# A change to a kernel

A Trainium2 kernel in raw Bass for eight cores. Each change is traced through the code before it is run; then its result is given, and at the end why.

## The inputs

From the reference program:

~~~python
D_MODEL = 1024
BATCH = 8
SEQ = 4096
DEPTH = 2
N_MIXERS = 2
D_FF = 2816
NORM_EPS = 1e-6
GLA_HEADS = 4
GLA_DK = D_MODEL // 2
GLA_DV = D_MODEL
GLA_HEAD_K = GLA_DK // GLA_HEADS
GLA_HEAD_V = GLA_DV // GLA_HEADS
GLA_GATE_RANK = 16
GLA_TAU = 16.0
GLA_CHUNK = 64
GLA_IN = 2 * GLA_DK + 2 * GLA_DV + GLA_GATE_RANK
DIFF_HEADS = 8
DIFF_HEAD_DIM = D_MODEL // (2 * DIFF_HEADS)
DIFF_V_DIM = 2 * DIFF_HEAD_DIM
DIFF_IN = 3 * D_MODEL
Q_BLOCK = 128
kernel_name = "hybrid_gla_diffattn_macaron"
def setup_inputs(seed: int = 0) -> dict:
    key = jax.random.key(seed)
    ks = iter(jax.random.split(key, 64))
    def w(shape, fan_in):
        return jax.random.normal(next(ks), shape, jnp.float32) * (fan_in ** -0.5)
    def gain(n):
        return 1.0 + 0.02 * jax.random.normal(next(ks), (n,), jnp.float32)
    def small(shape, s):
        return s * jax.random.normal(next(ks), shape, jnp.float32)
    inp = {"x": jax.random.normal(next(ks), (BATCH, SEQ, D_MODEL), jnp.float32)}
    inp["l0_norm_ffn1"] = gain(D_MODEL)
    inp["l0_ffn1_w_in"] = w((D_MODEL, 2 * D_FF), D_MODEL)
    inp["l0_ffn1_w_down"] = w((D_FF, D_MODEL), D_FF)
    inp["l0_norm_mix"] = gain(D_MODEL)
    inp["l0_gla_w_in"] = w((D_MODEL, GLA_IN), D_MODEL)
    inp["l0_gla_w_gate2"] = w((GLA_GATE_RANK, GLA_DK), GLA_GATE_RANK)
    inp["l0_gla_b_gate2"] = small((GLA_DK,), 0.1)
    inp["l0_gla_norm_out"] = gain(GLA_HEAD_V)
    inp["l0_gla_w_out"] = w((GLA_DV, D_MODEL), GLA_DV)
    inp["l0_norm_ffn2"] = gain(D_MODEL)
    inp["l0_ffn2_w_in"] = w((D_MODEL, 2 * D_FF), D_MODEL)
    inp["l0_ffn2_w_down"] = w((D_FF, D_MODEL), D_FF)
    inp["l1_norm_ffn1"] = gain(D_MODEL)
    inp["l1_ffn1_w_in"] = w((D_MODEL, 2 * D_FF), D_MODEL)
    inp["l1_ffn1_w_down"] = w((D_FF, D_MODEL), D_FF)
    inp["l1_norm_mix"] = gain(D_MODEL)
    inp["l1_diff_w_in"] = w((D_MODEL, DIFF_IN), D_MODEL)
    inp["l1_diff_lambda_q1"] = small((DIFF_HEAD_DIM,), 0.1)
    inp["l1_diff_lambda_k1"] = small((DIFF_HEAD_DIM,), 0.1)
    inp["l1_diff_lambda_q2"] = small((DIFF_HEAD_DIM,), 0.1)
    inp["l1_diff_lambda_k2"] = small((DIFF_HEAD_DIM,), 0.1)
    inp["l1_diff_norm_out"] = gain(DIFF_V_DIM)
    inp["l1_diff_w_out"] = w((D_MODEL, D_MODEL), D_MODEL)
    inp["l1_norm_ffn2"] = gain(D_MODEL)
    inp["l1_ffn2_w_in"] = w((D_MODEL, 2 * D_FF), D_MODEL)
    inp["l1_ffn2_w_down"] = w((D_FF, D_MODEL), D_FF)
    inp["final_norm"] = gain(D_MODEL)
    return inp
~~~

## The kernel

This version passes the check below. Parts that the changes do not touch are left out, as marked.

~~~python
import numpy as np
import ml_dtypes
from collections import Counter
from contextlib import ExitStack
import concourse.bass as bass
import concourse.mybir as mybir
from concourse.bass_utils import run_bass_kernel_spmd
F32 = mybir.dt.float32
BF16 = mybir.dt.bfloat16
ALU = mybir.AluOpType
AF = mybir.ActivationFunctionType
D = 1024
# ... lines 13 to 16 left out
TT = 512
NS = TT // 128
NT = SEQ // TT
# ... lines 20 to 48 left out
class Tl:
    def __init__(self, name, dsem=None):
        self.name = name
        self.w = None
        self.r = []
        self.dsem = dsem
        self.dead = False
        self.wt = 0.0
        self.rt = 0.0
        self.weng = None
        self.qr = []
        self.qw = []
        self.open = False
    def idle(self):
        return not (self.qr or self.qw or self.open)
class K:
    def __init__(self, nc, stack, dry):
# ... lines 66 to 76 left out
        self.ninst = 0
        self.dcnt = {}
        self.live = []
        self.dfree = 0.0
        self.rows = False
        self.train = []
    def new_sem(self, name):
        self.nsem += 1
        if self.dry:
            return None
        return self.stack.enter_context(self.nc.semaphore(f"s_{name}_{self.nsem}"))
    def dsem(self, name):
        key = ("dma", name, self.nsem)
        self.semof[key] = self.new_sem("d" + name)
        self.dcnt[key] = 0
        return key
    def tile(self, name, dma=False):
        t = Tl(name)
        if dma:
            t.dsem = self.dsem(name)
        return t
    def view(self, name, lo, hi, dsem=None):
        t = Tl(name, dsem)
        t.lo, t.hi = lo, hi
        pend = {}
        for o in list(self.live):
            if o.lo < hi and lo < o.hi:
                if not o.idle():
                    raise RuntimeError(f"view {name} over {o.name} in use")
                for d in ([o.w] if o.w else []) + o.r:
                    if pend.get(d[0], 0) < d[1]:
                        pend[d[0]] = d[1]
                t.rt = max(t.rt, o.wt, o.rt)
                self.live.remove(o)
                o.dead = True
        t.r = list(pend.items())
        self.live.append(t)
        return t
    def area_idle(self, lo, hi):
        return all(o.idle() for o in self.live if o.lo < hi and lo < o.hi)
    def _deps(self, eng, reads, writes):
        deps = {}
        for t in list(reads) + list(writes):
            if t.dead:
                raise RuntimeError(f"use of retired view {t.name}")
        def add(d):
            if d is None:
                return
            key, c = d
            if deps.get(key, 0) < c:
                deps[key] = c
        for t in reads:
            add(t.w)
        for t in writes:
            add(t.w)
            for d in t.r:
                add(d)
        return deps
    def _wait(self, eng, deps):
        for key, c in deps.items():
            if eng.ordered and key[0] == eng.name:
                continue
            if eng.known.get(key, 0) >= c:
                continue
            if key[0] != "dma":
                src = self.engs[key[0]]
                if key == src.key and c > src.count:
                    raise RuntimeError(f"wait on unissued inc: {eng.name} waits {key} {c} > {src.count}")
            if not self.dry:
                eng.h.wait_ge(self.semof[key], c)
            self.nwaits += 1
            eng.known[key] = c
            if key[0] != "dma":
# ... lines 150 to 154 left out
    def op(self, eng, fn, reads=(), writes=(), inc=True, us=0.2, rows=False):
# ... lines 156 to 158 left out
        st = eng.t
        for t in reads:
            if t.wt > st:
                st = t.wt
        for t in writes:
            if t.rt > st:
                st = t.rt
            if t.wt > st and not (eng.ordered and t.weng is eng):
                st = t.wt
        eng.t = st + us
        eng.busy += us
        vis = eng.t + eng.lat
        for t in reads:
            if vis > t.rt:
                t.rt = vis
        for t in writes:
            t.wt = vis
# ... lines 176 to 193 left out
        if not self.dry:
            for t in reads:
                t.r.append(my)
# ... lines 197 to 199 left out
    def dma(self, q, dst, src, pairs, us, train=False):
        assert dst.dsem is not None
        srcs = [] if src is None else (list(src) if isinstance(src, (list, tuple)) else [src])
        st = max([q.t] + [s.wt for s in srcs] + [dst.wt, dst.rt])
        ahead = self.train[-IN_FLIGHT] if train and len(self.train) >= IN_FLIGHT else None
        if ahead is not None:
            st = max(st, ahead[0])
        q.t = st + (0.6 if q is self.pool else 0.35 if q is self.act else 0.1)
        self.dfree = max(self.dfree, q.t) + us
        land = self.dfree + (CAST_LAT if q is self.pool else DMA_LAT)
        for s in srcs:
            s.rt = max(s.rt, land)
        dst.wt = land
        dst.weng = None
        if train:
            self.train.append([land, None, q.t])
        if self.dry:
            return
        deps = self._deps(q, srcs, [dst])
        if ahead is not None and deps.get(ahead[1][0], 0) < ahead[1][1]:
            deps[ahead[1][0]] = ahead[1][1]
        self._wait(q, deps)
        sem = self.semof[dst.dsem]
        for o, i in pairs():
            q.h.dma_start(out=o, in_=i).then_inc(sem, 16)
            self.dcnt[dst.dsem] += 16
        my = (dst.dsem, self.dcnt[dst.dsem])
        for t in srcs:
            t.r.append(my)
        dst.w = my
        dst.r = []
        if train:
            self.train[-1][1] = my
# ... lines 233 to 236 left out
        self.eng, self.body, self.reads, self.writes = eng, body, reads, writes
        self.prio, self.seq, self.guard, self.bank = prio, seq, guard, bank
class Req:
    __slots__ = ("reads", "writes", "guard", "bank", "slots", "ctl", "alt")
    def __init__(self, reads=(), writes=(), guard=None, bank=False, slots=(), ctl=False, alt=None):
        self.reads, self.writes, self.guard = reads, writes, guard
        self.bank, self.slots, self.ctl, self.alt = bank, slots, ctl, alt
class Stream:
    def __init__(self, gen, prio, wait=0.0):
        self.gen, self.prio, self.wait = gen, prio, wait
# ... lines 247 to 256 left out
class Sched:
# ... lines 258 to 267 left out
    def post(self, eng, body, reads=(), writes=(), prio=5, guard=None, bank=False, lazy=None):
        self.seq += 1
        o = Op(eng, body, tuple(reads), tuple(writes), prio, self.seq, guard, bank, lazy)
        for t in o.reads:
            t.qr.append(o)
        for t in o.writes:
            t.qw.append(o)
        eng.ops.append(o)
        return o
    def hold(self, t):
        self.seq += 1
        o = Op(None, None, (), (t,), 0, self.seq, None, False, None)
        t.qw.append(o)
# ... lines 281 to 284 left out
    def op_ready(self, o):
# ... lines 286 to 295 left out
        for t in o.reads:
# ... lines 297 to 299 left out
            if t.wt > r:
                r = t.wt
        for t in o.writes:
# ... lines 303 to 308 left out
            if t.wt > r:
                r = t.wt
            if t.rt > r:
                r = t.rt
# ... lines 313 to 319 left out
    def req_ready(self, q):
# ... lines 321 to 329 left out
        for t in q.reads:
            if t.qw:
                return None
            if t.wt > r:
                r = t.wt
        for t in q.writes:
            if t.qw or t.qr or t.open:
                return None
            if t.rt > r:
                r = t.rt
            if t.wt > r and t.weng is not self.k.pe:
                r = t.wt
# ... lines 342 to 351 left out
    def best(self, e):
        cands = []
        for o in e.ops:
            r = self.op_ready(o)
            if r is not None:
                cands.append((r, o.prio, o.seq, o, None))
        if e is self.k.pe:
            for n, s in enumerate(self.streams):
# ... lines 360 to 362 left out
                if r is not None:
                    cands.append((r, s.prio, n, None, s))
                if s.req.alt is not None:
                    r = self.req_ready(s.req.alt)
                    if r is not None:
                        cands.append((r, LAST, n, None, s))
        if not cands:
            return None
        st = max(e.t, min(c[0] for c in cands))
        lim = st + 0.02
        cands = [c for c in cands if c[0] <= lim + (c[4].wait if c[4] and c[1] is not LAST else 0.0)]
        c = min(cands, key=lambda c: (c[1], c[0] + self.nudge(), c[2])) if len(cands) > 1 else cands[0]
        return max(st, c[0]), c
    def poll(self):
        again = True
        while again:
            again = False
            for s in list(self.streams):
# ... lines 381 to 386 left out
    def run(self):
        k = self.k
        while True:
# ... lines 390 to 397 left out
            _, e, (r, prio, n, o, s) = pick
# ... lines 399 to 419 left out
NKV = 6
# ... lines 421 to 431 left out
KVW = 512 + 4 * 130
# ... lines 433 to 438 left out
A_QT = 0
A_KV = A_QT + 8 * TT * 2
A_PT = A_KV + NKV * KVW * 2
# ... lines 442 to 452 left out
def ffn_slots(fi, part):
    b = fi * W_FFN
    return list(range(b, b + 22)) if part == "gu" else list(range(b + 22, b + 34))
def build_nc():
    wseq = program(None, None)[0]
    best = None
    for variant in range(24):
        nxt, t, _ = program(None, wseq, variant)
        if best is None or t < best[0]:
            best = (t, wseq, variant, nxt)
    _, _, variant, wseq = best
    for _ in range(2):
        nxt, t, _ = program(None, wseq, variant)
# ... lines 466 to 473 left out
def program(nc, wseq, variant=0):
# ... lines 475 to 477 left out
    PE, ACT, DVE, POOL, SP = k.pe, k.act, k.dve, k.pool, k.sp
    sc = Sched(k, variant)
    post = sc.post
# ... lines 481 to 487 left out
        def rearrange(self, p, **kw):
            return self
    fake = Fake()
    def din(name, shape, dt=F32):
        if dry:
            return fake
        return nc.dram_tensor(name, list(shape), dt, kind="ExternalInput").ap()
# ... lines 495 to 507 left out
    kvc = fake if dry else nc.dram_tensor("kvc", [8, NT, 128, KVW], BF16).ap()
    def sb(name, shape, dt):
        if dry:
            return fake
        return stack.enter_context(nc.sbuf_tensor("sb_" + name, list(shape), dt))
    ident = sb("ident", [128, 128], BF16); t_ident = k.tile("ident", dma=True)
    trib = sb("trib", [128, 128], BF16); t_trib = k.tile("trib", dma=True)
    mask = sb("mask", [128, 128], BF16); t_mask = k.tile("mask", dma=True)
    norms = sb("norms", [128, 7, KC], F32); t_norms = k.tile("norms", dma=True)
    wg2b = sb("wg2b", [17, GLA_DK], BF16); t_wg2b = k.tile("wg2b", dma=True)
    ggout = sb("ggout", [128, 256], F32); t_ggout = k.tile("ggout", dma=True)
    dgout = sb("dgout", [128, 128], F32); t_dgout = k.tile("dgout", dma=True)
    lams = sb("lams", [128, 8], F32); t_lams = k.tile("lams")
    gf = sb("gf", [128, D], F32); t_gf = k.tile("gf", dma=True)
    xt = sb("xt", [128, 2, NS, D], F32)
    t_xt = [[k.tile(f"xt{p}_{s}", dma=True) for s in range(NS)] for p in range(2)]
    hT = sb("hT", [128, 2, KC, TT], BF16)
    t_hT = [[k.tile(f"hT{p}_{s}") for s in range(NS)] for p in range(2)]
    wring = [sb(f"wring{i}", [128, SLOT], BF16) for i in range(NRING)]
    t_wring = [k.tile(f"wring{i}", dma=True) for i in range(NRING)]
# ... lines 528 to 532 left out
    xin = sb("xin", [128, D], F32); t_xin = k.tile("xin", dma=True)
# ... lines 534 to 538 left out
    t_ssq = [[k.tile(f"ssq{p}_{s}") for s in range(NS)] for p in range(2)]
    rstd = sb("rstd", [128, 2, NS], F32)
    t_rstd = [[k.tile(f"rstd{p}_{s}") for s in range(NS)] for p in range(2)]
# ... lines 542 to 545 left out
    t_dec = [[k.tile(f"dec{p}_{s}") for s in range(NS)] for p in range(2)]
    sml = [sb(f"sml{i}", [128, 32], F32) for i in range(2)]
    t_sml = [[k.tile(f"sml{i}_{j}") for j in range(3)] for i in range(2)]
# ... lines 549 to 553 left out
    def carve(p, lo, nbytes, dt, pattern=None, **kw):
        lo += p * WB
        ap = work[:, lo // 2:(lo + nbytes) // 2]
        if dt == F32:
            ap = ap.bitcast(F32)
        if pattern:
            ap = ap.rearrange(pattern, **kw)
        return ap
    def view(p, name, lo, hi, dsem=None):
        return k.view(name, p * WB + lo, p * WB + hi, dsem)
    def settled(p, lo, hi):
        return Req(guard=lambda: k.area_idle(p * WB + lo, p * WB + hi), ctl=True)
    psall = fake if dry else stack.enter_context(nc.psum_tensor("ps_all", [128, 8, 512], F32))
    bank = [psall[:, i, :] for i in range(8)]
    t_bank = [k.tile(f"bank{i}") for i in range(8)]
    def bank_bf(i):
        return bank[i].bitcast(BF16).rearrange("p (a b) -> p a b", a=KC)
    lock = {"own": None}
    ALL, LOW = tuple(range(8)), (0, 1)
    def pick_bank():
        bi, bt = None, 0.0
        for i in (ALL if lock["own"] is None else LOW):
# ... lines 576 to 578 left out
            v = t.rt if t.weng is PE else max(t.wt, t.rt)
# ... lines 580 to 582 left out
    def pick_group(most, until):
        c = []
        for i in (ALL if lock["own"] is None else LOW)[1:]:
            t = t_bank[i]
            if not (t.open or t.qr or t.qw):
                c.append((t.rt if t.weng is PE else max(t.wt, t.rt), i))
# ... lines 589 to 594 left out
        t_bank[b].open = True
    def closed(b):
        t_bank[b].open = False
    R_EPS_D, R_EPS_GLA, R_EPS_DIFF = D * EPS, 256 * EPS, 128 * EPS
    def load(dst, t, src, us, prio=5, q=None, after=()):
        post(q or SP, lambda: k.dma(q or SP, t, after, lambda: [(dst, src)], us), reads=after, writes=[t], prio=prio)
    def load_x(t, s, after=()):
        p = t % 2
        r0 = t * TT + s * 128
        post(SP, lambda: k.dma(SP, t_xt[p][s], after, lambda: [(xt[:, p, s, :], x_d[r0:r0 + 128, :])], 1.65),
# ... lines 605 to 617 left out
    def dve(fn, reads=(), writes=(), us=0.2, prio=5, guard=None):
        post(DVE, lambda: k.op(DVE, fn, reads, writes, us=us), reads, writes, prio, guard)
    def act_(fn, reads=(), writes=(), us=0.2, prio=5):
        post(ACT, lambda: k.op(ACT, fn, reads, writes, us=us), reads, writes, prio)
    def pool(fn, reads=(), writes=(), us=0.2, prio=5):
# ... lines 623 to 625 left out
    def scale_const(ap, t, v, us=0.3, prio=6):
# ... lines 627 to 660 left out
    def ring_load(key, i):
# ... lines 662 to 670 left out
        else:
# ... lines 672 to 686 left out
            ts = Tl(f"scr{sid}", wst_sem[i])
# ... lines 688 to 730 left out
        post(ACT, body, [t_xt[p][s]], [t_junk, t_ssq[p][s]], prio=4)
# ... lines 732 to 745 left out
        post(POOL, body, [t_ssq[p][s], t_cst], [t_ssq[p][s], t_rstd[p][s]], prio=1)
    def post_tr(src_fn, t_src, p, s, n_idx, hold):
        t_src = t_src if isinstance(t_src, list) else [t_src]
        def body(b):
            pt = bank_bf(b)
            for kc in range(KC):
                k.op(PE, lambda: nc.tensor.transpose(pt[:, kc, :], src_fn(kc), ident[:]),
                     reads=t_src + [t_ident], writes=[t_bank[b]], inc=(kc == KC - 1), us=MM128)
# ... lines 754 to 763 left out
        post(PE, body, t_src + [t_ident], (), prio=(0, 0), bank=True)
    def post_norm(p, s, n_idx, src=None):
        post_rstd(p, s)
        src, t_src = src or (xt[:, p, s, :], t_xt[p][s])
        hold = sc.hold(t_hT[p][s])
        def body():
            free = [i for i in range(NHB) if t_hb[i].idle()]
            i = min(free, key=lambda i: t_hb[i].rt)
            k.op(DVE, lambda: nc.vector.tensor_scalar(out=hb[i][:], in0=src,
                                                      scalar1=rstd[:, p, s:s + 1], scalar2=None, op0=ALU.mult),
                 reads=[t_rstd[p][s], t_src], writes=[t_hb[i]], us=0.76)
            post_tr(lambda kc: hb[i][:, kc * 128:(kc + 1) * 128], t_hb[i], p, s, n_idx, hold)
        post(DVE, body, [t_rstd[p][s], t_src], (), prio=3,
# ... lines 777 to 783 left out
    def early_norm(t, s):
        p = t % 2
        r0 = t * TT + s * 128
        post(SP, lambda: k.dma(SP, t_xin, None, lambda: [(xin[:], x_d[r0:r0 + 128, :])], 1.65),
             writes=[t_xin], prio=2)
        for of in range(2):
# ... lines 790 to 793 left out
            post(ACT, body, [t_xin], [t_junk, t_ssq[p][s]], prio=4)
        post_rstd(p, s)
        def body():
            free = [i for i in range(NHB) if t_hb[i].idle()]
            i = min(free, key=lambda i: t_hb[i].rt)
# ... lines 799 to 803 left out
        post(DVE, body, [t_rstd[p][s], t_xin], (), prio=3, guard=lambda: any(t.idle() for t in t_hb))
    def early_place(t):
        p = t % 2
        for s in range(NS):
# ... lines 808 to 810 left out
            post_tr(lambda kc, i=i: hb[i][:, kc * 128:(kc + 1) * 128], t_hb[i], p, s, 0, sc.hold(t_hT[p][s]))
        early[t] = True
    normed = Counter()
    out_sems = [[k.dsem(f"out{p}_{s}") for s in range(NS)] for p in range(2)]
    last_out = []
    def pipe_done(t, s, of, n_idx):
# ... lines 817 to 830 left out
        t_out = Tl(f"o{t}_{s}", out_sems[p][s])
        post(SP, lambda: k.dma(SP, t_out, t_xt[p][s], lambda: [(out_d[r0:r0 + 128, :], xt[:, p, s, :])], 1.65),
             reads=[t_xt[p][s]], writes=[t_out], prio=4)
        last_out.append(t_out)
        if t + 2 < NT:
            load_x(t + 2, s)
    def next_th():
        free = [i for i in range(NTH) if not t_th[i].open]
        return min(free, key=lambda i: (len(t_th[i].qr) + len(t_th[i].qw), t_th[i].rt))
    def ev_gate(b, lo=0, n=TT):
        q = next_th()
        tv = th[q][:, 0:n]
        act_(lambda: nc.scalar.activation(out=tv, in_=bank[b][:, lo:lo + n], func=AF.Tanh, scale=0.5),
             reads=[t_bank[b]], writes=[t_th[q], t_bank[b]], us=0.17 + n / 1200.0, prio=1)
        dve(lambda: nc.vector.scalar_tensor_tensor(out=tv, in0=tv, scalar=1.0, in1=bank[b][:, lo:lo + n],
# ... lines 846 to 849 left out
    def whole(t):
        return dict(lo=0, n=TT, area=t % 2, base=0, key=lambda sid: wkey(t, sid), ss=range(NS),
                    parts=((0, 256), (256, 128), (384, 128)))
    def half(t, g):
        tag = t + 200 if g == 0 else t
        return dict(lo=256 * g, n=256, area=(t + 1 - g) % 2, base=FFN_BYTES if g == 0 else 0,
                    key=lambda sid: (tag, sid), ss=(2 * g, 2 * g + 1),
                    parts=((256 * g, 128), (256 * g + 128, 128)))
    def ffn_gu(t, fi, f):
        p, lo0, n0, area, base = t % 2, f["lo"], f["n"], f["area"], f["base"]
        size = NHC * n0 * 2
        yield settled(area, base, base + size)
        act = f["act"] = carve(area, base, size, BF16, "p (c t) -> p c t", c=NHC)
        t_act = f["t_act"] = [view(area, f"act{c}", base + c * n0 * 2, base + (c + 1) * n0 * 2) for c in range(NHC)]
        slots = ffn_slots(fi, "gu")
        src = t_hT[p][lo0 // 128:(lo0 + n0) // 128]
        def mm(b, i, u, kc, lo, n):
            w = wring[i][:].rearrange("p (kc c) -> p kc c", kc=KC)
            k.op(PE, lambda: nc.tensor.matmul(bank[b][:, lo:lo + n], lhsT=w[:, kc, u * 128:(u + 1) * 128],
                                              rhs=hT[:, p, kc, lo:lo + n], start=(kc == 0), stop=(kc == KC - 1)),
                 reads=[t_wring[i]] + t_hT[p][lo // 128:(lo + n) // 128], writes=[t_bank[b]], inc=(kc == KC - 1),
# ... lines 871 to 885 left out
        bs = yield Req(reads=src[0:f["parts"][0][1] // 128], slots=(f["key"](slots[0]),), bank=4)
        for b in bs:
            opened(b)
        for lo, n in f["parts"]:
            for (c, u), b in zip(units, bs):
                key = f["key"](slots[c])
                yield Req(reads=t_hT[p][lo // 128:(lo + n) // 128], slots=(key,) if lo == lo0 else ())
                i = take(key)
                for kc in range(KC):
                    mm(b, i, u, kc, lo, n)
                if lo + n == lo0 + n0:
                    evict(c, u, b)
        for c, u in units[len(bs):]:
# ... lines 899 to 901 left out
            b = yield Req(reads=src, slots=(key,), bank=True)
            i = take(key)
            opened(b)
            for kc in range(4):
                mm(b, i, u, kc, lo0, n0)
            yield Req()
            for kc in range(4, 8):
                mm(b, i, u, kc, lo0, n0)
            evict(c, u, b)
    def ffn_down(t, fi, n_idx, f):
# ... lines 912 to 914 left out
        for of in range(2):
            for s in f["ss"]:
                b = None
                c0 = s * 128 - f["lo"]
# ... lines 919 to 944 left out
    def feat_unit(t, key, cc, b, kcs=range(KC)):
        p = t % 2
        i = take(key)
        w = wring[i][:].rearrange("p (kc c) -> p kc c", kc=KC)
        for kc in kcs:
            k.op(PE, lambda: nc.tensor.matmul(bank[b][:], lhsT=w[:, kc, cc * 128:(cc + 1) * 128],
                                              rhs=hT[:, p, kc, :], start=(kc == 0), stop=(kc == KC - 1)),
                 reads=[t_wring[i]] + t_hT[p], writes=[t_bank[b]], inc=(kc == KC - 1), us=MM512)
# ... lines 953 to 965 left out
    def tok_proj(t, sids, consumer, passes=None, ok=None):
        p = t % 2
        for hf, ss, tag in passes or [(hf, range(NS), None) for hf in range(2)]:
            keys = [wkey(t, sids[2 * hf + j]) if tag is None else (tag, sids[2 * hf + j]) for j in range(2)]
            for s in ss:
# ... lines 971 to 973 left out
                for kc in range(KC):
                    if kc == 4:
                        yield Req(slots=(keys[1],))
                    if kc % 4 == 0:
                        i = take(keys[kc // 4])
                    k.op(PE, lambda: nc.tensor.matmul(bank[b][:], lhsT=hT[:, p, kc, s * 128:(s + 1) * 128],
                                                      rhs=wring[i][:, (kc % 4) * 512:(kc % 4 + 1) * 512],
                                                      start=(kc == 0), stop=(kc == KC - 1)),
                         reads=[t_wring[i], t_hT[p][s]], writes=[t_bank[b]], inc=(kc == KC - 1), us=MM512)
                consumer(hf, s, b)
# ... lines 984 to 986 left out
    def out_proj(t, sids, n_idx, ok, gs=None):
        p = t % 2
        def cons(hf, s, b):
            dve(lambda: nc.vector.tensor_tensor(out=xt[:, p, s, hf * 512:(hf + 1) * 512], in0=bank[b][:],
                                                in1=xt[:, p, s, hf * 512:(hf + 1) * 512], op=ALU.add),
                reads=[t_bank[b], t_xt[p][s]], writes=[t_xt[p][s], t_bank[b]], us=0.69, prio=0)
            pipe_done(t, s, hf, n_idx)
        passes = None
        if gs:
            passes = [(hf, (2 * g, 2 * g + 1), t + 100 * g) for g in gs for hf in range(2)]
        yield from tok_proj(t, sids, cons, passes, ok)
    gst = {}
    def gate_pre(t):
# ... lines 1000 to 1002 left out
        sph = [carve(p, P + i * 1024, 1024, BF16) for i in range(NS)]
        t_sph = [view(p, f"sph{i}", P + i * 1024, P + (i + 1) * 1024) for i in range(NS)]
        spl = [carve(p, P + 4096 + i * 1024, 1024, BF16) for i in range(NS)]
        t_spl = [view(p, f"spl{i}", P + 4096 + i * 1024, P + 4096 + (i + 1) * 1024) for i in range(NS)]
        spf, t_spf = carve(p, P + 8192, 2048, F32), view(p, "spf", P + 8192, P + 10240)
        glr, t_glr = carve(p, P + 10240, 1024, BF16), view(p, "glr", P + 10240, P + 11264)
        g = gst[t] = dict(sph=sph, t_sph=t_sph, spl=spl, t_spl=t_spl, a=0, b=0, v=0, r=0, o=0, fin=0, tr=0)
        dve(lambda: nc.vector.memset(glr[0:17, :], 1.0), writes=[t_glr], us=0.55)
        key = wkey(t, W_GLA)
        for s in range(NS):
# ... lines 1013 to 1016 left out
            w = wring[i][:, 0:KC * GLA_R].rearrange("p (kc c) -> p kc c", kc=KC)
            for kc in range(KC):
                k.op(PE, lambda: nc.tensor.matmul(bank[b][0:16, 0:128], lhsT=w[:, kc, :], rhs=hT[:, p, kc, sl],
                                                  start=(kc == 0), stop=(kc == KC - 1)),
                     reads=[t_wring[i], t_hT[p][s]], writes=[t_bank[b]], inc=(kc == KC - 1), us=MM128)
# ... lines 1022 to 1029 left out
            def chain(s=s, b=b):
                act_(lambda: nc.scalar.activation(out=spf[:], in_=bank[b][:], func=AF.Exp, scale=-1.0),
                     reads=[t_bank[b]], writes=[t_spf, t_bank[b]], us=0.6, prio=1)
                act_(lambda: nc.scalar.activation(out=spf[:], in_=spf[:], func=AF.Ln, bias=cst[:, 5:6]),
# ... lines 1034 to 1040 left out
    def gate_sum(t, Eb, t_Eb, Ei, t_Ei):
        p = t % 2
        g = gst[t]
        for s in range(NS):
# ... lines 1045 to 1056 left out
            def exps(s=s, bT=bT, b=b):
                act_(lambda: nc.scalar.activation(out=Eb[:, :, s * 128:(s + 1) * 128], in_=bT, func=AF.Exp),
                     reads=[t_bank[b]], writes=t_Eb + [t_bank[b]], us=0.6, prio=1)
                act_(lambda: nc.scalar.activation(out=Ei[:, :, s * 128:(s + 1) * 128], in_=bT, func=AF.Exp,
# ... lines 1061 to 1066 left out
    def gla_proj(t):
# ... lines 1068 to 1070 left out
        Eb = carve(p, G_E, 8192, F32, "p (h t) -> p h t", h=4)
        t_Eb = [view(p, f"Eb{h}", G_E + h * 2048, G_E + (h + 1) * 2048) for h in range(4)]
        Ei = carve(p, G_E + 8192, 8192, F32, "p (h t) -> p h t", h=4)
        t_Ei = [view(p, f"Ei{h}", G_E + 8192 + h * 2048, G_E + 8192 + (h + 1) * 2048) for h in range(4)]
        sc.streams.append(Stream(gate_sum(t, Eb, t_Eb, Ei, t_Ei), (1, 2 + t)))
# ... lines 1076 to 1094 left out
        qd = carve(p, G_Q, 4096, BF16, "p (h t) -> p h t", h=4)
        t_qd = [view(p, f"qd{h}", G_Q + h * 1024, G_Q + (h + 1) * 1024) for h in range(4)]
        ki = carve(p, G_K, 4096, BF16, "p (h t) -> p h t", h=4)
# ... lines 1098 to 1103 left out
        g.update(qd=qd, t_qd=t_qd, ki=ki, t_ki=t_ki)
        sc.streams.append(Stream(gla_core(t), (1, 2 + t)))
        sc.streams.append(Stream(gla_fin(t), (1, 2 + t)))
        yield settled(p, G_E, G_E + 16384)
        vv = carve(p, G_E, 8192, BF16, "p (s c) -> p s c", s=NS)
        t_vv = [[view(p, f"vv{s}_{h}", G_E + s * 2048 + h * 1024, G_E + s * 2048 + (h + 1) * 1024) for h in range(2)]
                for s in range(NS)]
        sr = carve(p, G_E + 8192, 8192, BF16, "p (s c) -> p s c", s=NS)
        t_sr = [[view(p, f"sr{s}_{h}", G_E + 8192 + s * 2048 + h * 1024, G_E + 8192 + s * 2048 + (h + 1) * 1024)
                 for h in range(2)] for s in range(NS)]
        g.update(vv=vv, t_vv=t_vv, sr=sr, t_sr=t_sr)
        def v_cons(hf, s, b):
            g["v"] += 1
            dve(lambda: nc.vector.tensor_copy(out=vv[:, s, hf * 512:(hf + 1) * 512], in_=bank[b][:]),
                reads=[t_bank[b]], writes=[t_vv[s][hf], t_bank[b]], us=0.69, prio=0)
        def r_cons(hf, s, b):
            g["r"] += 1
            q = ev_gate(b)
            dve(lambda: nc.vector.tensor_tensor(
                out=sr[:, s, hf * 512:(hf + 1) * 512].rearrange("p (h c) -> p h c", h=2),
                in0=th[q][:].rearrange("p (h c) -> p h c", h=2),
                in1=ggout[:].unsqueeze(1).to_broadcast([128, 2, 256]), op=ALU.mult),
                reads=[t_th[q], t_ggout], writes=[t_sr[s][hf]], us=0.69, prio=3)
        yield from tok_proj(t, [W_GLA + 5 + j for j in range(4)], v_cons)
        yield from tok_proj(t, [W_GLA + 9 + j for j in range(4)], r_cons)
    def gla_core(t):
# ... lines 1130 to 1134 left out
        kt = [carve(p, C + i * 1024, 1024, BF16) for i in range(2)]
        t_kt = [view(p, f"kt{i}", C + i * 1024, C + (i + 1) * 1024) for i in range(2)]
        attm = [carve(p, C + 2048 + i * 1024, 1024, BF16, "p (h t) -> p h t", h=4) for i in range(2)]
        t_attm = [view(p, f"attm{i}", C + 2048 + i * 1024, C + 2048 + (i + 1) * 1024) for i in range(2)]
        g["osb"] = osb = [carve(p, C + 4096 + i * 2048, 2048, F32, "p (h v) -> p h v", h=2) for i in range(3)]
        g["t_osb"] = t_osb = [view(p, f"gosb{i}", C + 4096 + i * 2048, C + 4096 + (i + 1) * 2048) for i in range(3)]
        def S1(s):
# ... lines 1142 to 1158 left out
            act_(lambda: nc.scalar.copy(out=kt[am][:].rearrange("p (h d) -> p h d", h=4), in_=pt[:, 0:4, :]),
                 reads=[t_bank[b2]], writes=[t_kt[am], t_bank[b2]], us=0.59, prio=1)
        def S2(s):
            sl = slice(s * 128, (s + 1) * 128)
            am = s % 2
            for j in range(2):
# ... lines 1165 to 1178 left out
                def cp(o=osb[n % 3], to=t_osb[n % 3], b=b, ob=ob):
                    if lock["own"] is None:
                        act_(lambda: nc.scalar.copy(out=o[:], in_=ob), reads=[t_bank[b]], writes=[to, t_bank[b]],
# ... lines 1182 to 1211 left out
    def gla_fin(t):
        p = t % 2
        g = gst[t]
        for n in range(2 * NS):
# ... lines 1216 to 1218 left out
            def norm(s=s, j=j, osb=osb, to=to, m=gsm[n % 2], tm=t_gsm[n % 2]):
                for h in range(2):
                    def sq(h=h):
                        act_(lambda: nc.scalar.activation(out=junk[:, 0:256], in_=osb[:, h, :],
# ... lines 1223 to 1225 left out
                post(POOL, lambda: rstd_ops(m[:, 4:6], m[:, 0:2], R_EPS_GLA, 2, tm, tm, 0.71),
                     [tm, t_cst], [tm], prio=1)
                for h in range(2):
                    def fin(h=h):
                        o = sr[:, s, j * 512 + h * 256:j * 512 + (h + 1) * 256]
                        dve(lambda: nc.vector.scalar_tensor_tensor(out=o, in0=osb[:, h, :], scalar=m[:, 4 + h:5 + h],
                                                                   in1=o, op0=ALU.mult, op1=ALU.mult),
                            reads=[to, tm, t_sr[s][j]], writes=[t_sr[s][j]], us=0.45, prio=1)
                    fin()
            norm()
            g["fin"] += 1
            if j == 1:
                def tr(s=s):
                    hold = sc.hold(t_hT[p][s])
                    post_tr(lambda kc: sr[:, s, kc * 128:(kc + 1) * 128], t_sr[s], p, s, None, hold)
                tr()
                g["tr"] += 1
    kst_sem = [[k.dsem(f"kst{p}_{i}") for i in range(8)] for p in range(2)]
    vst_sem = [[[k.dsem(f"vst{p}_{i}_{h}") for h in range(4)] for i in range(2)] for p in range(2)]
    kv_sem = [[k.dsem(f"kv{p}_{i}") for i in range(NKV)] for p in range(2)]
    t_kc, t_vc = {}, {}
    ast = {}
    def diff_proj(t):
        p = t % 2
        yield settled(p, 0, ATT_BYTES)
        qT = carve(p, A_QT, 8 * TT * 2, BF16, "p (h t) -> p h t", h=8)
        t_qT = [view(p, f"qT{h}", A_QT + h * TT * 2, A_QT + (h + 1) * TT * 2) for h in range(8)]
        VB = 4 * 4 * 130 * 2
        vst = [carve(p, A_PT + i * VB, VB, BF16, "p (h s c) -> p h s c", h=4, s=4) for i in range(2)]
        vst_flat = [carve(p, A_PT + i * VB, VB, BF16, "p (h c) -> p h c", h=4) for i in range(2)]
        t_vst = [view(p, f"vst{i}", A_PT + i * VB, A_PT + (i + 1) * VB) for i in range(2)]
        kv = [carve(p, A_KV + i * KVW * 2, KVW * 2, BF16) for i in range(NKV)]
        t_kv = [view(p, f"kv{i}", A_KV + i * KVW * 2, A_KV + (i + 1) * KVW * 2, dsem=kv_sem[p][i])
# ... lines 1259 to 1265 stand in the diff
                if (h, b) not in t_kc or (h, b) not in t_vc:
                    break
                n = st["ld"] % NKV
                st["ld"] += 1
                def go(n=n, h=h, b=b):
                    k.dma(SP, t_kv[n], [t_kc[h, b], t_vc[h, b]], lambda: [(kv[n][:, :], kvc[h, b, :, :])], 1.1)
                post(SP, go, [t_kc[h, b], t_vc[h, b]], [t_kv[n]], prio=2)
        kv_issue()
        ast[t] = dict(qT=qT, t_qT=t_qT, kv=kv, t_kv=t_kv, its=its, st=st, kv_issue=kv_issue)
        for i in range(2):
# ... lines 1276 to 1287 stand in the diff
                        post(ACT, lambda: k.dma(ACT, tv, t_vst[hf],
                                               lambda: [(kvc[h, t, :, 512:KVW], vst_flat[hf][:, hh, :])], 0.7),
                             [t_vst[hf]], [tv], prio=2)
                    st_()
        def q_cons(c, b):
            st["q"] += 1
# ... lines 1294 to 1299 stand in the diff
            post(ACT, lambda: k.dma(ACT, tk, t_qT[c], lambda: [(kvc[c, t, :, 0:512], qT[:, c, :])], 0.7),
                 [t_qT[c]], [tk], prio=2)
            kv_issue()
        yield from tok_proj(t, [W_DIFF + 8 + j for j in range(4)], v_cons)
        yield from feat_proj(t, [W_DIFF + 4 + j for j in range(4)], k_cons)
        ast[t]["kids"] = Stream(attention(t), (1, 2))
        sc.streams.append(ast[t]["kids"])
        yield from feat_proj(t, [W_DIFF + j for j in range(4)], q_cons)
    def att_its(t):
        its = []
        for g in range(2):
            for h in range(8):
                u = []
                for b in range(t + 1):
                    if b < t:
                        prs = [(0, False), (2, False)]
                    else:
                        prs = [(0, True)] if g == 0 else [(0, False), (2, True)]
                    for n, (kb, dg) in enumerate(prs):
                        u.append(dict(g=g, h=h, b=b, kb=kb, diag=dg, kvf=(n == 0), kvl=(n == len(prs) - 1),
                                      first=False, last=False))
                u[0]["first"] = True
                u[-1]["last"] = True
                its += u
        return its
    def attention(t):
        p = t % 2
        a = ast[t]
        qT, t_qT, kv, t_kv, its, st = a["qT"], a["t_qT"], a["kv"], a["t_kv"], a["its"], a["st"]
        yield settled(p, A_PT, ATT_BYTES)
        yield Req(guard=lambda: lock["own"] is None and st["ld"] > 0 and st["q"] > 0, ctl=True)
        me = ("att", t)
        lock["own"] = me
        pT = [carve(p, A_PT + i * 2048, 2048, BF16, "p (m q) -> p m q", m=2) for i in range(3)]
        t_pT = [view(p, f"pT{i}", A_PT + i * 2048, A_PT + (i + 1) * 2048) for i in range(3)]
        osb = [carve(p, A_OSB + i * 2080, 2080, F32, "p (j m c) -> p j m c", j=2, m=2) for i in range(2)]
        t_osb = [view(p, f"osb{i}", A_OSB + i * 2080, A_OSB + (i + 1) * 2080) for i in range(2)]
        og = carve(p, A_OG, 4096, BF16, "p (j c) -> p j c", j=2)
# ... lines 1338 to 1342 left out
        def exps(n):
# ... lines 1344 to 1346 left out
            act_(lambda: nc.scalar.activation(out=pT[pi][:, :, 0:ncol], in_=psall[:, b0:b0 + 2, 0:ncol],
# ... lines 1348 to 1357 left out
            st["nqk"] = n + 1
        def qk(n):
# ... lines 1360 to 1364 left out
            for kk in range(2):
                for m in range(2):
# ... lines 1367 to 1369 left out
                    k.op(PE, lambda: nc.tensor.matmul(psall[:, b0 + m, kk * 256:kk * 256 + w], lhsT=lhs,
                                                      rhs=qT[m * 64:(m + 1) * 64, h, qs:qs + w],
                                                      start=True, stop=True),
                         reads=[t_kv[ki], t_qT[h]], writes=[t_bank[b0 + m]], inc=(kk == 1),
                         us=0.5 * w / 256 * MM256, rows=True)
        def qk_gen():
            n = 0
            for it in its:
                if it["kvf"]:
                    st["cur"] += 1
                it["kn"], it["ki"] = st["cur"], st["cur"] % NKV
            def ask(n, m, alt=None):
                its_ = its[n:n + m]
                b = 2 + 2 * (n % 2)
                return Req(reads=[t_kv[it["ki"]] for it in its_] + [t_qT[it["h"]] for it in its_],
                           writes=t_bank[b:b + 2] if len(its_) == 1 else t_bank[2:6],
                           guard=lambda: (st["npv"] >= n - 2 and its_[-1]["kn"] < st["ld"]
                                          and st["q"] > its_[-1]["h"]), alt=alt)
            while n < N:
# ... lines 1389 to 1393 left out
                if w == 2:
                    if st["npv"] >= n - 1:
                        exps(n + 1)
                    else:
                        late_exp.append(n + 1)
                n += w
        def pv_gen():
            un = -1
            for n in range(N):
                it = its[n]
                pi = n % 3
                if st["nqk"] <= n:
                    yield Req(guard=lambda: st["nqk"] > n, ctl=True)
                ki = it["ki"]
                yield Req(reads=[t_pT[pi], t_kv[ki]], writes=[t_bank[6], t_bank[7]])
                for kk in range(2):
                    for j in range(2):
# ... lines 1411 to 1417 left out
                        for m in range(2):
                            v = kv[ki][:, 512 + (it["kb"] + kk) * 130:512 + (it["kb"] + kk) * 130 + 129]
                            k.op(PE, lambda: nc.tensor.matmul(obv[j][:, m, 0:129], lhsT=pT[pi][:, m, c0:c0 + 128],
                                                              rhs=v, start=(it["first"] and kk == 0 and m == 0),
                                                              stop=(lastj and m == 1), skip_group_check=True),
                                 reads=[t_pT[pi], t_kv[ki]], writes=[t_bank[6 + j]], inc=(m == 1), us=MM128)
                st["npv"] = n + 1
                if late_exp and n + 1 >= late_exp[0] - 2:
                    exps(late_exp.pop())
                if it["kvl"]:
                    st["rel"] += 1
# ... lines 1429 to 1432 left out
            lock["own"] = None
        soon = (0, 0) if t < 3 else (4, 3)
        def fin(un):
# ... lines 1436 to 1449 left out
            post(DVE, small, [to, t_lams], [ts[0], ts[1]], prio=soon[1])
# ... lines 1451 to 1460 left out
            for j in range(2):
                def sq(j=j):
                    act_(lambda: nc.scalar.activation(out=junk[:, 0:128], in_=o[:, j, 0, 0:128], func=AF.Square,
# ... lines 1464 to 1466 left out
            post(POOL, lambda: rstd_ops(sm[:, 12:14], sm[:, 8:10], R_EPS_DIFF, 2, ts[2], ts[2], 0.71),
# ... lines 1468 to 1475 left out
            if h == 7:
                g = un // 8
                for j in range(2):
                    def tr(j=j):
                        hold = sc.hold(t_hT[p][2 * g + j])
                        post_tr(lambda kc: og[:, j, kc * 128:(kc + 1) * 128], t_og[j], p, 2 * g + j, None, hold)
                        st["tr"] += 1
                    tr()
# ... lines 1484 to 1488 left out
    def mark(t, name):
        marks.append((t, name, k.pe.t))
# ... lines 1491 to 1497 left out
    def tile_gen(t):
# ... lines 1499 to 1503 left out
        sc.streams.append(Stream(gate_pre(t), (1, 2 + t)))
# ... lines 1505 to 1508 left out
        yield from out_proj(t, [W_GLA + 13 + j for j in range(4)], 2, lambda s: gst[t]["tr"] > s)
# ... lines 1510 to 1518 left out
        if t == NT - 1:
            sc.streams.append(Stream(tail_gen(t, 0), (2, t + 2)))
# ... lines 1521 to 1525 left out
        yield from out_proj(t, [W_DIFF + 12 + j for j in range(4)], 5, lambda s: ast[t]["st"]["tr"] > s,
# ... lines 1527 to 1531 left out
        if t + 2 < NT:
            for s in range(2, NS):
                early_norm(t + 2, s)
            sc.streams.append(Stream(early_place(t + 2), (1, 2)))
# ... lines 1536 to 1539 left out
    def tail_gen(t, g):
        f = half(t, g)
        yield from out_proj(t, [W_DIFF + 12 + j for j in range(4)], 5, lambda s: ast[t]["st"]["tr"] > s, (g,))
# ... lines 1543 to 1546 left out
    def start(t):
        s = Stream(tile_gen(t), (2, t))
        main[t] = s
        sc.streams.append(s)
# ... lines 1551 to 1574 left out
def pack_weights(f):
# ... lines 1576 to 1589 left out
        for of in range(2):
            for j in range(6):
                rows(i * W_FFN + 22 + of * 6 + j, wd[j * 512:min(DFF, (j + 1) * 512), of * 512:(of + 1) * 512])
    def halves(sid, a):
        for hf in range(2):
            for j in range(2):
                rows(sid + 2 * hf + j, a[j * 512:(j + 1) * 512, hf * 512:(hf + 1) * 512])
# ... lines 1597 to 1609 left out
def make_in_maps(inputs, n_cores=8):
# ... lines 1611 to 1624 left out
    for ci in range(n_cores):
        m = dict(shared)
        m["x"] = np.ascontiguousarray(x[ci])
        maps.append(m)
    return maps
def kernel(**inputs):
    nc = build_nc()
    in_maps = make_in_maps(inputs, 8)
    res = run_bass_kernel_spmd(nc, in_maps, core_ids=list(range(8)))
    return np.stack([np.asarray(r["out"], dtype=np.float32) for r in res.results], axis=0)
~~~

## The check

Each version is built for the chip and then run in the instruction-level simulator with its race detector on. The run must end, and the outputs must be finite and agree with the reference within bounds. A version can fail by a data race, a semaphore race, a deadlock, NaN or inf, wrong values, a read of memory that it has not written, or a refusal by the build. The simulator fills memory that was never written with NaN and refuses most reads of bytes that still belong to an earlier tile. The race detector takes semaphore waits and drains, with what follows from them, as order. Queue order serves between TensorE's matmuls and transposes, except in the row-tile case below; on another engine it does not order a compute instruction's write after an earlier compute instruction's read, whatever the distance. It also counts as data races, when nothing orders them, two engines on one PSUM bank and 32-partition quadrant, reads included; two matmuls from different row tiles of one tiling mode into one bank and quadrant; and two Pool instructions in which different Q7 cores both read or both write the same 16 partitions, the cores being counted from each operand's start partition. A wait on an engine's compute instruction covers its earlier compute instructions. Most reads of SBUF or PSUM bytes last written under another tensor's name are refused, padding included.

## Change 1, to the kernel above

~~~diff
--- before.py
+++ after.py
@@ -1259,7 +1259,9 @@
                 for i in range(NKV)]
         its = att_its(t)
         blks = [(it["h"], it["b"]) for it in its if it["kvf"]]
-        st = {"ld": 0, "rel": 0, "nqk": 0, "npv": 0, "cur": -1, "q": 0, "tr": 0}
+        own = NKV if t == 0 else 0
+        kvall = carve(p, A_KV, NKV * KVW * 2, BF16, "p (n w) -> p n w", n=NKV)
+        st = {"ld": own, "rel": 0, "nqk": 0, "npv": 0, "cur": -1, "q": 0, "tr": 0}
         def kv_issue():
             while st["ld"] < len(blks) and st["ld"] < st["rel"] + NKV:
                 h, b = blks[st["ld"]]
@@ -1276,12 +1278,21 @@
             def ones(i=i):
                 dve(lambda: nc.vector.memset(vst[i][:, :, :, 128:130], 1.0), writes=[t_vst[i]], us=0.2)
             ones()
+        if own:
+            dve(lambda: nc.vector.memset(kvall[:, :, 512:KVW].rearrange("p n (s c) -> p n s c", s=4)[:, :, :, 128:130],
+                                         1.0), writes=t_kv, us=0.2)
         def v_cons(hf, s, b):
-            act_(lambda: nc.scalar.copy(out=vst[hf][:, :, s, 0:128],
-                                        in_=bank[b].rearrange("p (h c) -> p h c", h=4)),
-                 reads=[t_bank[b]], writes=[t_vst[hf], t_bank[b]], us=0.59, prio=1)
+            n = min(4, max(0, own - 4 * hf))
+            src = bank[b].rearrange("p (h c) -> p h c", h=4)
+            if n:
+                act_(lambda: nc.scalar.copy(out=kvall[:, 4 * hf:4 * hf + n, 512 + s * 130:512 + s * 130 + 128],
+                                            in_=src[:, 0:n, :]),
+                     reads=[t_bank[b]], writes=t_kv[4 * hf:4 * hf + n] + [t_bank[b]], us=0.17 + n * 0.105, prio=1)
+            if n < 4:
+                act_(lambda: nc.scalar.copy(out=vst[hf][:, n:4, s, 0:128], in_=src[:, n:4, :]),
+                     reads=[t_bank[b]], writes=[t_vst[hf], t_bank[b]], us=0.17 + (4 - n) * 0.105, prio=1)
             if s == NS - 1:
-                for hh in range(4):
+                for hh in range(n, 4):
                     def st_(hh=hh):
                         h = hf * 4 + hh
                         tv = t_vc[h, t] = Tl(f"vc{h}_{t}", vst_sem[p][hf][hh])
@@ -1294,6 +1305,13 @@
             dve(lambda: nc.vector.tensor_copy(out=qT[:, c, :], in_=bank[b][:]),
                 reads=[t_bank[b]], writes=[t_qT[c], t_bank[b]], us=0.69, prio=0)
         def k_cons(c, b):
+            if c < own:
+                act_(lambda: nc.scalar.copy(out=kvall[:, c, 0:512], in_=bank[b][:]),
+                     reads=[t_bank[b]], writes=[t_kv[c], t_bank[b]], us=0.59, prio=1)
+                tk = t_kc[c, t] = t_vc[c, t] = Tl(f"kc{c}_{t}", kst_sem[p][c])
+                post(ACT, lambda: k.dma(ACT, tk, t_kv[c], lambda: [(kvc[c, t, :, :], kvall[:, c, :])], 1.1),
+                     [t_kv[c]], [tk], prio=2)
+                return
             act_(lambda: nc.scalar.copy(out=qT[:, c, :], in_=bank[b][:]),
                  reads=[t_bank[b]], writes=[t_qT[c], t_bank[b]], us=0.59, prio=1)
             tk = t_kc[c, t] = Tl(f"kc{c}_{t}", kst_sem[p][c])
~~~

### Trace

1. The diff, hunk by hunk.
- Hunk 1: adds `own = NKV if t == 0 else 0` (6 for tile 0) and `kvall`, a bf16 carve [128, 6, 1032] over `A_KV`. `st["ld"]` starts at `own`.
- Hunk 2a: for tile 0, a VectorE memset of 1.0 into columns 128:130 of each 130-wide V block of all six slots, `writes=t_kv`.
- Hunk 2b: `v_cons` copies `n` heads from the bank into `kvall`, the other `4 - n` into `vst[hf]`. V stores run for `hh in range(n, 4)`.
- Hunk 3: `k_cons` for `c < own` copies K into `kvall[:, c, 0:512]`, posts one ScalarE-queue DMA of the whole slot to `kvc[c, t]` on `kst_sem[p][c]`, sets `t_kc` and `t_vc` to that one `Tl`, and returns before `kv_issue()`.

2. Tiles 1 to 7. `own = 0` gives `n = min(4, max(0, -4*hf)) = 0`. The copy becomes `vst[hf][:, 0:4, s, 0:128]` from `src[:, 0:4, :]`, and `range(0, 4)` stores all heads. `c < 0` never holds. Only the `us` estimate moves, 0.17 + 0.42 = 0.59, the old figure.

3. Layout. `KVW = 512 + 4*130 = 1032` elements, 2064 bytes. `kv[i]` starts at `A_KV + i*2064`; `kvall[:, i, :]` starts at the same byte. Both are slices of `work`, so no new tensor name appears and no space is added. `t_kv[i]` covers exactly those bytes.

4. Slot mapping for tile 0. `att_its(0)`: g = 0 gives one item per head (`prs = [(0, True)]`), g = 1 gives two per head with `kvf` on the first. So `blks` = (0,0) to (7,0), then (0,0) to (7,0) again, 16 blocks. In `qk_gen`, `ki = cur % NKV`: blocks 0 to 5 are heads 0 to 5 in slots 0 to 5. Does the direct write put head h in slot h? With hf = 0, n = 4: slots 0:4 take bank heads 0:4, global heads 0 to 3. With hf = 1, n = min(4, 6 - 4) = 2: slots 4:6 take `src[:, 0:2, :]`, heads 4 and 5. Heads 6 and 7 go to `vst[1][:, 2:4, s, 0:128]` and are stored with hh = 2, 3, h = 6, 7. K of head c lands in slot c. The mapping holds.

5. Inner layout. `pv_gen` reads `kv[ki][:, 512 + (kb+kk)*130 : ... + 129]`. The new copy writes `512 + s*130 : 512 + s*130 + 128`: 512:640 for s = 0, 902:1030 for s = 3. The memset writes 640:642, 770:772, 900:902, 1030:1032. With K in 0:512, all 1032 columns of slots 0 to 5 are written, so the whole-slot store reads no unwritten byte. Column 128 of each block holds the 1.0 that the 129-wide read needs.

6. Operand legality. The memset pattern is [128, 6, 4, 2] with steps 1032, 130, 1, inside one partition row; the old memset on `vst` was also four-dimensional, but the point rests on the Trainium skill, "SBUF — State Buffer": an operand is a start address with step and count pairs in a 4-D layout, a step of 32768 elements being too large for the 16-bit field. The step 1032 fits. The copies read fp32 PSUM on ScalarE and write bf16 SBUF at even byte offsets. The store is bf16 to bf16, so no cast is asked of the ScalarE queue.

7. Ordering of writes into `t_kv`. Memset (VectorE) then copy (ScalarE): `_deps` does `add(t.w)` for each written tile, so the copy waits on the memset's count. The views inherit earlier users through `t.r = list(pend.items())`, which the memset, as first writer, waits on. Posting order is memset, four V copies, K copy, store; the queue tests in `op_ready` that keep this order are left out. Same-engine pairs: `_wait` skips only when `eng.ordered`, whose setting is left out; the V and K copies touch disjoint columns anyway. The two copies for hf = 1 read one bank from one engine and both list `t_bank[b]` as written, so no second engine shares it.

8. The store's read. `k.dma(ACT, tk, t_kv[c], ...)` takes `t_kv[c].w`, the K copy, as a dependency. That wait on ScalarE covers the earlier V copies, which in turn waited on the memset. `dst.dsem` is `kst_sem[0][c]`, used once for tile 0 per head, value 16; tile 2 brings it to 32. `vst_sem[0][0][*]` and `vst_sem[0][1][0:2]` are skipped, and since `dcnt` counts at issue, later values stay consistent.

9. Can slot 0 be reloaded while its store is in flight? Block 6 (head 6) loads into `n = 6 % 6 = 0`. `dma` appends `my` to `t.r` of each source, so `t_kv[0].r` holds (`kst_sem[0][0]`, 16). The SP load writes `t_kv[0]`, and `_deps` adds every `t.r` entry: the store and the QK and PV matmuls. TensorE reads between do not clear `r`. The store is posted during `k_cons`, ahead of the load, and sits in `qr` until it runs. This suspicion closes at `for t in srcs: t.r.append(my)`.

10. Progress. `kv_issue` needs `ld < rel + 6`; with ld = 6, rel = 0 nothing issues, so the call dropped for c < 6 would have done nothing. After head 0's PV, `rel` = 1 and block 6 can issue; the lines after `st["rel"] += 1` (1429 to 1432) are left out. A call there is needed by every tile, since 16 or more blocks pass through 6 slots. Blocks 6, 7 find `t_kc` and `t_vc` from the old path. Blocks 8 to 13 reload heads 0 to 5 into slots 2, 3, 4, 5, 0, 1 from `kvc[h, 0]`, with sources `[tk, tk]`; the dependency map merges the duplicate into one wait for 16. Block 15 goes to slot 3. In `post`, the duplicate enters `qr` twice; its removal is left out, and `qr` of `tk` gates only later writers, of which there are none.

11. Early guards. `st["ld"] > 0` now holds at once, but `attention` starts only after all `k_cons` calls, and still needs `settled(p, A_PT, ATT_BYTES)` and `st["q"] > 0`. `ask` reads `t_kv[ki]`, and `req_ready` returns None while `t.qw` holds a pending copy. The matmul then waits on `t_kv[ki].w`, the K copy. `vst[0]` for tile 0 gets only its memset, runs, and goes idle.

12. `qT[:, c]` for c < 6 is now first written by `q_cons` on VectorE, which carries the view's inherited waits, before QK reads it under `st["q"] > h`.

13. Later tiles. Tile 1 may load (h, 0) only once `t_kc` has the key; the load reads `tk`, posted after the store with `qw` pending, and waits on its 16. The DRAM bytes match the old layout: K 0:512, V and ones 512:1032.

14. Weighing. No fault follows from the printed lines. The riskiest new access is the reload of slot 0 over the in-flight store, closed in step 9. The forecast is a pass.

Verdict before the run: it passes the check (chance of passing: 85 in 100).

### Result

The version failed with a data race.

~~~text
RaceCondition: Single-core race (core 0)
WRITE(sb_work) without proper synchronization with prior op READ(sb_work) that updates s_dvst0_1_2_98 to 16, but this WRITE only waited on s_dvst0_1_2_98 >= 0. The prior op is SDMA packets on HWDGE queue of Activation (qActDynamicHW) engines 0,1,2,3,4,5,6,7,8,9,10,11,12,13,14,15 (#0 on engine 0).
Prior Instruction I-8391 : ACT DMACopy out=[dt.bfloat16@kvc_set+6341120:[[1032, 128], [1, 520]]] in=[dt.bfloat16@sb_work_set+13408:[[34976, 128], [1, 520]]] queue=qActDynamicHW mode=Copy oob_is_err=True cce_op=AluOpType.bypass single_packet=False ant_dge_precooked=True  update:S[s_dvst0_1_2_98]+=16
Current Instruction I-8571 : DVE TensorCopy out=[dt.float32@sb_work_set+6680:[[17488, 128], [130, 4], [1, 129]]] in=[dt.float32@ps_all_set+3072:[[4096, 128], [256, 4], [1, 129]]]  update:S[s_dve0_3]++1
~~~

## Trying a fix

The prior op is the ACT store of head 6, reading `vst[1]` at byte 26816; the current op is a DVE copy into `osb[0]`, bytes 26720 to 28800, with no wait on that store. `vst[1]` spans 24736 to 28896. In `attention`, `pT[2]` (24672 to 26720) overlaps it first; `self.live.remove(o)` then drops the whole view, so `osb[0]` and `osb[1]` inherit nothing from it. Previously head 0's load waited for its K store, whose ring writes follow the earlier V-store reads; PE and DVE followed. `own = NKV` removes that load. A repair must keep dependencies on the bytes a new view leaves uncovered. Doing so in `view` also mends `pT[1]` and the `kv` slots, whose 2064-byte bounds can cut older views.

~~~diff
--- before.py
+++ after.py
@@ -110,4 +110,11 @@
                 self.live.remove(o)
                 o.dead = True
+                for a, b in ((o.lo, lo), (hi, o.hi)):
+                    if a < b:
+                        rest = Tl(o.name)
+                        rest.lo, rest.hi = a, b
+                        rest.w, rest.r = o.w, list(o.r)
+                        rest.wt, rest.rt = o.wt, o.rt
+                        self.live.append(rest)
         t.r = list(pend.items())
         self.live.append(t)
~~~

The remainder of `vst[1]` from 26720 stays in `live`, so `osb[0]` takes both V-store counts of 16 and `osb[1]` takes the last 96 bytes' counts. Remainders are idle and refer only to issued work, so `area_idle` gains no block and no wait points forward. No SBUF or semaphore is added. The extra `rt` values can shift the chosen schedule, and another ordering that the removed loads supplied may still show; a pass is likely. Chance of passing: 85 in 100.

The patched version passed the check.

The run confirms that the remainder closes the race; the patched version was not run on a chip. It cures the fault and keeps the change, though a remainder carries the whole old view's waits, even for bytes outside it. No run tested the `pT[1]` and `kv` cases separately. "`osb[0]`" rests on the left-out `A_OSB`. "A repair must keep dependencies" is too strict: any wait that orders the first write of `osb[0]` after the store would serve for this pair.

## Why change 1 failed

The rule: the first write to a new view must come after the last write and every pending read of its bytes. `view` hands these to the first overlapper alone, so a later view over the rest is safe only where other waits order it. `settled` does not supply this: it tests the queues through `idle()`, not a store's semaphore.

The passing kernel has the same gap. Two waits on head 0's K store covered it: slot 0's load, and VectorE's own `q_cons` copy. The Trainium skill, "DMA: Bandwidth & Descriptors", says a later descriptor's completion on one engine's queue implies that earlier ones have finished reading. Both stores span 128 partitions and so all 16 engines, and the K store's full count therefore covers the V store's reads on each of them. The change took away both.

On a chip nothing orders the pair either; a late store would put wrong V for head 6 into `kvc` (not run).

The trace in hindsight. Step 11 missed the fault: it counted "still needs `settled(p, A_PT, ATT_BYTES)`" among the remaining guards and remarked only on `vst[0]`, which "goes idle". Idle means that the store has been issued, not that it has finished reading.

Step 7 said that the views "inherit earlier users" and quoted `t.r = list(pend.items())`, but not `self.live.remove(o)` a few lines above it. The stores of heads 6 and 7 read 26816:28896, beyond the end of `pT[2]`.

Step 10 said the dropped `kv_issue()` call "would have done nothing". That holds for `ld` = 6, but the waits lost with tile 0's six initial loads went unlisted. Step 12 saw that `q_cons` became the first writer of `qT[:, c]` for c < 6, but not that its wait on the K store, on VectorE itself, left with the staging of K there.

Step 14 therefore named the wrong riskiest access, and its forecast of a pass was false. The slot mapping of step 4 and the reload order of step 9 hold.

To carry over. When a change removes a DMA round trip, list the waits that leave with it, and check each in-flight DMA whose SBUF bytes are later re-carved. Confirm that every new view over those bytes, not only the first to overlap them, inherits the DMA's semaphore or is ordered after it by another wait.
